# Sharing the first strip's low-part subtraction between GPSIMD and VectorE in the projection-and-select stage, with new semaphore accounting and a partly unrolled PE strip loop

A Trainium2 kernel in raw Bass, reviewed for correctness before it was run.

## The reference

~~~python
import jax, jax.numpy as jnp
from jax import lax
import numpy as np
D_MODEL = 1024
BATCH = 1
SEQ = 1024
DEPTH = 2
HEAD_DIM = 64
N_HEADS = D_MODEL // HEAD_DIM
N_HEADS_A = N_HEADS // 2
N_HEADS_B = N_HEADS - N_HEADS_A
N_HEADS_C = N_HEADS
IDX_HEADS = 16
IDX_DIM = 64
TOPK_MAX = 256
DIL_PATTERNS = ((128, 1), (512, 4), (2048, 16))
Q_BLOCK = 128
D_FF = 2816
CONV_WIDTH = 3
P_DIM = 256
ROPE_THETA = 10000.0
EPS = 1e-6
N_EVEN = (DEPTH + 1) // 2
N_ODD = DEPTH // 2
EVEN_SPLITS = (N_HEADS_A * HEAD_DIM,) * 3 + (N_HEADS_A,) + (N_HEADS_B * HEAD_DIM,) * 3 + (IDX_HEADS * IDX_DIM, IDX_DIM, IDX_HEADS)
WIN_EVEN = int(sum(EVEN_SPLITS))
WIN_ODD = 3 * N_HEADS_C * HEAD_DIM
kernel_name = "fox_dsa_dilated_hybrid_trunk"
def rmsnorm(x, g):
    xf = x.astype(jnp.float32)
    y = xf * lax.rsqrt(jnp.mean(xf * xf, axis=-1, keepdims=True) + EPS)
    return (y * g.astype(jnp.float32)).astype(x.dtype)
def rope(x, pos):
    half = x.shape[-1] // 2
    inv_freq = ROPE_THETA ** (-jnp.arange(half, dtype=jnp.float32) / half)
    ang = pos.astype(jnp.float32)[:, None] * inv_freq[None, :]
    cos = jnp.cos(ang)[None, :, None, :]
    sin = jnp.sin(ang)[None, :, None, :]
    xf = x.astype(jnp.float32)
    x1, x2 = xf[..., :half], xf[..., half:]
    return jnp.concatenate([x1 * cos - x2 * sin, x2 * cos + x1 * sin], axis=-1).astype(x.dtype)
def fox_attention(q, k, v, log_f):
    B, S, H, D = q.shape
    scale = D ** -0.5
    c = jnp.cumsum(log_f, axis=1).transpose(0, 2, 1)
    kpos = jnp.arange(S)
    def block(i):
        t0 = i * Q_BLOCK
        qb = lax.dynamic_slice_in_dim(q, t0, Q_BLOCK, axis=1)
        cb = lax.dynamic_slice_in_dim(c, t0, Q_BLOCK, axis=2)
        s = jnp.einsum('bqhd,bkhd->bhqk', qb, k, preferred_element_type=jnp.float32) * scale
        s = s + cb[..., :, None] - c[..., None, :]
        qpos = t0 + jnp.arange(Q_BLOCK)
        causal = kpos[None, :] <= qpos[:, None]
        prob = jax.nn.softmax(jnp.where(causal[None, None], s, -jnp.inf), axis=-1)
        return jnp.einsum('bhqk,bkhd->bqhd', prob.astype(v.dtype), v)
    out = lax.map(block, jnp.arange(S // Q_BLOCK))
    return out.transpose(1, 0, 2, 3, 4).reshape(B, S, H, D)
def dsa_attention(q, k, v, q_idx, k_idx, w_idx, topk):
    B, S, H, D = q.shape
    scale = D ** -0.5
    kpos = jnp.arange(S)
    gather = jax.vmap(lambda arr, idx: arr[idx])
    def block(i):
        t0 = i * Q_BLOCK
        qpos = t0 + jnp.arange(Q_BLOCK)
        qi = lax.dynamic_slice_in_dim(q_idx, t0, Q_BLOCK, axis=1)
        wi = lax.dynamic_slice_in_dim(w_idx, t0, Q_BLOCK, axis=1).astype(jnp.float32)
        qb = lax.dynamic_slice_in_dim(q, t0, Q_BLOCK, axis=1)
        logits = jnp.einsum('bqhd,bkd->bqhk', qi, k_idx, preferred_element_type=jnp.float32)
        score = jnp.einsum('bqh,bqhk->bqk', wi, jax.nn.relu(logits))
        visible = kpos[None, :] <= qpos[:, None]
        score = jnp.where(visible[None], score, -jnp.inf)
        _, sel = lax.top_k(score, topk)
        valid = sel <= qpos[None, :, None]
        ks = gather(k, sel)
        vs = gather(v, sel)
        s = jnp.einsum('bqhd,bqkhd->bhqk', qb, ks, preferred_element_type=jnp.float32) * scale
        s = jnp.where(valid[:, None], s, -jnp.inf)
        prob = jax.nn.softmax(s, axis=-1)
        return jnp.einsum('bhqk,bqkhd->bqhd', prob.astype(v.dtype), vs)
    out = lax.map(block, jnp.arange(S // Q_BLOCK))
    return out.transpose(1, 0, 2, 3, 4).reshape(B, S, H, D)
def dilated_window(q, k, v, window, dil):
    B, S, H, D = q.shape
    span = window // dil
    unit = dil * Q_BLOCK
    s_pad = -(-S // unit) * unit
    n_chunk = s_pad // unit
    scale = D ** -0.5
    def to_sub(x):
        x = jnp.pad(x, ((0, 0), (0, s_pad - S), (0, 0), (0, 0)))
        x = x.reshape(B, s_pad // dil, dil, H, D).transpose(0, 2, 1, 3, 4)
        return x.reshape(B, dil, n_chunk, Q_BLOCK, H, D)
    def with_prev(x):
        prev = jnp.pad(x, ((0, 0), (0, 0), (1, 0), (0, 0), (0, 0), (0, 0)))[:, :, :-1]
        return jnp.concatenate([prev, x], axis=3)
    qs = to_sub(q)
    kk = with_prev(to_sub(k))
    vv = with_prev(to_sub(v))
    s = jnp.einsum('brcqhd,brckhd->brchqk', qs, kk, preferred_element_type=jnp.float32) * scale
    qi = jnp.arange(Q_BLOCK)[:, None]
    kj = jnp.arange(2 * Q_BLOCK)[None, :]
    dist = qi + Q_BLOCK - kj
    band = (dist >= 0) & (dist <= span)
    before_start = (jnp.arange(n_chunk) == 0)[:, None, None] & (kj < Q_BLOCK)[None]
    mask = band[None] & ~before_start
    s = jnp.where(mask[None, None, :, None], s, -jnp.inf)
    m = jnp.max(s, axis=-1, keepdims=True)
    e = jnp.exp(s - m)
    den = jnp.sum(e, axis=-1)
    o = jnp.einsum('brchqk,brckhd->brcqhd', e, vv.astype(jnp.float32)) / den.transpose(0, 1, 2, 4, 3)[..., None]
    lse = (m[..., 0] + jnp.log(den)).transpose(0, 1, 2, 4, 3)
    o = o.reshape(B, dil, s_pad // dil, H, D).transpose(0, 2, 1, 3, 4).reshape(B, s_pad, H, D)[:, :S]
    lse = lse.reshape(B, dil, s_pad // dil, H).transpose(0, 2, 1, 3).reshape(B, s_pad, H)[:, :S]
    return o, lse
def dilated_attention(q, k, v):
    outs, lses = [], []
    for window, dil in DIL_PATTERNS:
        o, lse = dilated_window(q, k, v, window, dil)
        outs.append(o)
        lses.append(lse)
    alpha = jax.nn.softmax(jnp.stack(lses, axis=0), axis=0)
    return jnp.einsum('pbsh,pbshd->bshd', alpha, jnp.stack(outs, axis=0)).astype(q.dtype)
def even_mixer(h, w_in, b_f, qn_a, kn_a, qn_b, kn_b, w_out):
    B, S, _ = h.shape
    pos = jnp.arange(S)
    topk = min(TOPK_MAX, S // 4)
    proj = h @ w_in
    cuts = [int(c) for c in np.cumsum(EVEN_SPLITS)[:-1]]
    qa, ka, va, fa, qb, kb, vb, qi, ki, wi = jnp.split(proj, cuts, axis=-1)
    heads = lambda t, n: t.reshape(B, S, n, HEAD_DIM)
    qa = rmsnorm(heads(qa, N_HEADS_A), qn_a)
    ka = rmsnorm(heads(ka, N_HEADS_A), kn_a)
    log_f = jax.nn.log_sigmoid(fa.astype(jnp.float32) + b_f.astype(jnp.float32))
    out_a = fox_attention(qa, ka, heads(va, N_HEADS_A), log_f)
    qb = rope(rmsnorm(heads(qb, N_HEADS_B), qn_b), pos)
    kb = rope(rmsnorm(heads(kb, N_HEADS_B), kn_b), pos)
    qi = rope(qi.reshape(B, S, IDX_HEADS, IDX_DIM), pos) * (IDX_DIM ** -0.5)
    ki = rope(ki[:, :, None, :], pos)[:, :, 0, :]
    wi = wi * (IDX_HEADS ** -0.5)
    out_b = dsa_attention(qb, kb, heads(vb, N_HEADS_B), qi, ki, wi, topk)
    merged = jnp.concatenate([out_a.reshape(B, S, -1), out_b.reshape(B, S, -1)], axis=-1)
    return merged @ w_out
def odd_mixer(h, w_in, qn_c, kn_c, w_out):
    B, S, _ = h.shape
    pos = jnp.arange(S)
    q, k, v = jnp.split(h @ w_in, 3, axis=-1)
    q = rope(rmsnorm(q.reshape(B, S, N_HEADS_C, HEAD_DIM), qn_c), pos)
    k = rope(rmsnorm(k.reshape(B, S, N_HEADS_C, HEAD_DIM), kn_c), pos)
    v = v.reshape(B, S, N_HEADS_C, HEAD_DIM)
    return dilated_attention(q, k, v).reshape(B, S, -1) @ w_out
def causal_dwconv(x, w, b):
    c = x.shape[-1]
    y = lax.conv_general_dilated(x, w[:, None, :].astype(x.dtype), window_strides=(1,),
                                 padding=[(CONV_WIDTH - 1, 0)],
                                 dimension_numbers=('NWC', 'WIO', 'NWC'),
                                 feature_group_count=c)
    return y + b
def conv_ffn(h, w_gate, w_up, conv_w, conv_b, w_down):
    g = causal_dwconv(h @ w_gate, conv_w, conv_b)
    return (jax.nn.gelu(g) * (h @ w_up)) @ w_down
def setup_inputs(seed: int = 0) -> dict:
    key = jax.random.key(seed)
    ks = jax.random.split(key, 24)
    f32 = jnp.float32
    nrm = lambda k, shape, sc: jax.random.normal(k, shape, f32) * sc
    gain = lambda k, shape: 1.0 + 0.05 * jax.random.normal(k, shape, f32)
    return {
        "x": nrm(ks[0], (BATCH, SEQ, D_MODEL), 1.0),
        "p": nrm(ks[1], (DEPTH, BATCH, SEQ, P_DIM), 1.0),
        "norm_mix": gain(ks[2], (DEPTH, D_MODEL)),
        "w_in_even": nrm(ks[3], (N_EVEN, D_MODEL, WIN_EVEN), D_MODEL ** -0.5),
        "b_forget": 3.0 + 0.5 * jax.random.normal(ks[4], (N_EVEN, N_HEADS_A), f32),
        "q_norm_a": gain(ks[5], (N_EVEN, HEAD_DIM)),
        "k_norm_a": gain(ks[6], (N_EVEN, HEAD_DIM)),
        "q_norm_b": gain(ks[7], (N_EVEN, HEAD_DIM)),
        "k_norm_b": gain(ks[8], (N_EVEN, HEAD_DIM)),
        "w_in_odd": nrm(ks[9], (N_ODD, D_MODEL, WIN_ODD), D_MODEL ** -0.5),
        "q_norm_c": gain(ks[10], (N_ODD, HEAD_DIM)),
        "k_norm_c": gain(ks[11], (N_ODD, HEAD_DIM)),
        "w_out": nrm(ks[12], (DEPTH, D_MODEL, D_MODEL), 0.5 * D_MODEL ** -0.5),
        "norm_ffn": gain(ks[13], (DEPTH, D_MODEL)),
        "w_gate": nrm(ks[14], (DEPTH, D_MODEL, D_FF), D_MODEL ** -0.5),
        "w_up": nrm(ks[15], (DEPTH, D_MODEL, D_FF), D_MODEL ** -0.5),
        "conv_w": nrm(ks[16], (DEPTH, CONV_WIDTH, D_FF), CONV_WIDTH ** -0.5),
        "conv_b": nrm(ks[17], (DEPTH, D_FF), 0.02),
        "w_down": nrm(ks[18], (DEPTH, D_FF, D_MODEL), 0.5 * D_FF ** -0.5),
        "norm_ple": gain(ks[19], (DEPTH, D_MODEL)),
        "w_ple_gate": nrm(ks[20], (DEPTH, D_MODEL, D_MODEL), D_MODEL ** -0.5),
        "w_ple_proj": nrm(ks[21], (DEPTH, P_DIM, D_MODEL), 0.5 * P_DIM ** -0.5),
    }
def reference(x, p, norm_mix, w_in_even, b_forget, q_norm_a, k_norm_a, q_norm_b, k_norm_b,
              w_in_odd, q_norm_c, k_norm_c, w_out, norm_ffn, w_gate, w_up, conv_w, conv_b,
              w_down, norm_ple, w_ple_gate, w_ple_proj):
    for i in range(DEPTH):
        h = rmsnorm(x, norm_mix[i])
        j = i // 2
        if i % 2 == 0:
            x = x + even_mixer(h, w_in_even[j], b_forget[j], q_norm_a[j], k_norm_a[j],
                               q_norm_b[j], k_norm_b[j], w_out[i])
        else:
            x = x + odd_mixer(h, w_in_odd[j], q_norm_c[j], k_norm_c[j], w_out[i])
        h = rmsnorm(x, norm_ffn[i])
        x = x + conv_ffn(h, w_gate[i], w_up[i], conv_w[i], conv_b[i], w_down[i])
        gate = jax.nn.sigmoid(rmsnorm(x, norm_ple[i]) @ w_ple_gate[i])
        x = x + gate * (p[i] @ w_ple_proj[i])
    return x
_drawn_inputs = setup_inputs
def setup_inputs(seed=0):
    import zlib
    import numpy as np
    out = dict(_drawn_inputs(seed))
    spreads = {}
    factors = {'norm_mix': 4.154,
     'q_norm_a': 8.0,
     'k_norm_a': 8.0,
     'q_norm_b': 8.0,
     'k_norm_b': 8.0,
     'q_norm_c': 8.0,
     'k_norm_c': 8.0,
     'conv_b': 6.852,
     'norm_ple': 8.0}
    for name, (base, spread) in spreads.items():
        noise = np.random.default_rng([zlib.crc32(name.encode()), seed]).standard_normal(out[name].shape)
        drawn = base * np.exp(spread * noise) if base else spread * noise
        out[name] = __import__('jax').numpy.asarray(drawn.astype(out[name].dtype))
    for name, factor in factors.items():
        out[name] = (out[name] * factor).astype(out[name].dtype)
    return out
~~~

## The kernel before

This version passed the check below.

Parts that the change does not touch are left out, as marked.

~~~python
from collections import namedtuple
from contextlib import ExitStack
import numpy as np
import concourse.bass as bass
from concourse import mybir
ALU = mybir.AluOpType
ACT = mybir.ActivationFunctionType
AX_X = mybir.AxisListType.X
F32 = mybir.dt.float32
F32R = mybir.dt.float32r
BF16 = mybir.dt.bfloat16
I32 = mybir.dt.int32
P = 128
D = 1024
SEQ = 1024
NT = SEQ // P
KD = D // P
HD = 64
FF = 2816
NFB = FF // P
PD = 256
IDXH = 16
TOPK = 256
TSEL = TOPK // P
EPS = 1e-6
NEG = -1e30
DIL = ((128, 1), (512, 4), (2048, 16))
SCALE = HD ** -0.5
QA, KA, QB, KB_, QI = (512 * n for n in range(5))
PROJW = 3072
F_AT, KI_AT, WI_AT = 0, 8, 72
TAILW = 88
INDEX_SRC = [3080, 3592]
HEADS_SRC = [0, 512, 1544, 2056, 1024, 2568]
ODD_VALUES = (4, 5)
def host_tables():
# ... lines 37 to 47 left out
    fold = np.concatenate([np.tile(np.eye(HD), (2, 1)), np.zeros((P, HD))], 1)
# ... lines 49 to 57 left out
class Stage:
# ... lines 59 to 66 left out
    def sb(self, name, shape, dt=F32):
        return self.ctx.enter_context(self.nc.sbuf_tensor(f"{self.name}_{name}", shape, dt))
    def ps(self, name, shape, dt=F32):
        return self.ctx.enter_context(self.nc.psum_tensor(f"{self.name}_{name}", shape, dt))
    def sem(self, name):
        self.used.append(self.nc.alloc_semaphore(f"{self.name}_{name}"))
# ... lines 73 to 79 left out
class Feed:
# ... lines 81 to 132 left out
    def rest(self, dve, t):
        for h in range(2):
            dve.wait_ge(self.rounded, 2 * t + h + 1)
            dve.tensor_tensor(self.lo[self.part(t, h)], self.banks[t % 2][h].rearrange("p (k n) -> p k n", n=P),
                              self.hi[self.part(t, h)].bitcast(F32), ALU.subtract).then_inc(self.rested, 1)
    def ready(self, pe, t):
        pe.wait_ge(self.rested, 2 * (t + 1))
def index_projection_stage(nc, name, x, x_src, square, square_src, gain, hi, lo, strips, tails, proj, at, tail, rope):
    S = len(strips)
    CH = 4
    kc = KD // CH
    TW = 96
    half = SEQ // 2
    HALF = HD // 2
    ident = square[:, 0, :]
    with Stage(nc, name) as st:
# ... lines 149 to 170 left out
        def _(sp):
            def load(n):
                s, c = n // CH, n % CH
                if n >= 2:
                    sp.wait_ge(lo_ready, n - 1)
                sp.dma_start(raw[:, n % 2, :, :], strips[s][c * kc * P:(c + 1) * kc * P, :]
                             .rearrange("(k p) n -> p k n", p=P)).then_inc(raw_in[n % 2], 16)
# ... lines 178 to 207 left out
        def _(act):
            def split(n):
                act.wait_ge(raw_in[n % 2], 16 * (n // 2 + 1))
                act.activation(w_hi[:, n // CH, n % CH * kc:(n % CH + 1) * kc, :], raw[:, n % 2, :, :], ACT.Copy).then_inc(hi_ready, 1)
            def square(t):
                act.wait_ge(x_in[t], 16)
# ... lines 214 to 246 left out
        def _(pool):
            def low(n):
                pool.wait_ge(hi_ready, n + 1)
                part = (slice(None), n // CH, slice(n % CH * kc, (n % CH + 1) * kc), slice(0, 512))
                pool.tensor_tensor(w_lo[part], raw[:, n % 2, :, :], w_hi[part].bitcast(F32), ALU.subtract).then_inc(lo_ready, 1)
            feed.prepare(pool)
            feed.root(pool, 0)
# ... lines 254 to 265 left out
        def _(dve):
# ... lines 267 to 270 left out
            def rotate(u):
# ... lines 272 to 284 left out
                dve.tensor_tensor(o[:, :, 0, :], a[:, :, 0, :], o[:, :, 0, :], ALU.add).then_inc(copied, 1)
                dve.tensor_tensor(o[:, :, 1, :], a[:, :, 1, :], o[:, :, 1, :], ALU.subtract).then_inc(copied, 1)
            scale(0)
            scale(1)
# ... lines 289 to 291 left out
            for u in range(NT * S):
# ... lines 293 to 298 left out
                if u == 6:
                    dve.wait_ge(tail_hi, 1)
                    dve.tensor_tensor(wt_lo[:, :, 0:TAILW], raw_t[:, :, 0:TAILW], wt_hi[:, :, 0:TAILW].bitcast(F32), ALU.subtract).then_inc(tail_lo, 1)
            key = tail[:, :, KI_AT:KI_AT + HD].rearrange("p t (i d) -> p t i d", i=2)
            part = feed.xn[:, 0, 0:NT * HD].rearrange("p (t i d) -> p t i d", i=2, d=HALF)
# ... lines 304 to 310 left out
            dve.tensor_tensor(key[:, :, 0, :], key[:, :, 0, :], part[:, :, 0, :], ALU.add).then_inc(key_step, 1)
            dve.tensor_tensor(key[:, :, 1, :], key[:, :, 1, :], part[:, :, 1, :], ALU.subtract).then_inc(key_step, 1)
        @block.tensor
        def _(pe):
# ... lines 315 to 317 left out
            for u in range(NT * S):
# ... lines 319 to 323 left out
                for k in range(KD):
                    if t == 0 and k % kc == 0:
                        pe.wait_ge(lo_ready, CH * s + k // kc + 1)
                    mm = mm3(pe, acc[:, u % 4, :], hi[:, k, t * P:(t + 1) * P], lo[:, k, t * P:(t + 1) * P],
                             w_hi[:, s, k, :], w_lo[:, s, k, :], k == 0, k == KD - 1)
# ... lines 329 to 346 left out
def projection_stage(nc, name, x, gain, hi, lo, ident, strips, proj, vsplit, stats):
    S = len(strips)
    QK = S - 2
    CH = 4
    kc = KD // CH
    G = 512 // HD
    with Stage(nc, name) as st:
# ... lines 354 to 369 left out
        NQK = NT * QK
        @block.sync
        def _(sp):
            def load(n):
                s, c = n // CH, n % CH
                if n >= 2:
                    sp.wait_ge(lo_ready, n - 1)
                sp.dma_start(raw[:, n % 2, :, :], strips[s][c * kc * P:(c + 1) * kc * P, :]
                             .rearrange("(k p) n -> p k n", p=P)).then_inc(raw_in[n % 2], 16)
# ... lines 379 to 397 left out
        def _(act):
            def split(n):
                s, c = n // CH, n % CH
                act.wait_ge(raw_in[n % 2], 16 * (n // 2 + 1))
                if s >= 2:
                    act.wait_ge(filled, NT * (s - 1))
                act.activation(w_hi[:, s % 2, c * kc:(c + 1) * kc, :], raw[:, n % 2, :, :], ACT.Copy).then_inc(hi_ready, 1)
            feed.square(act, 0)
            feed.square(act, 1)
# ... lines 407 to 437 left out
        def _(pool):
            def low(n):
                s, c = n // CH, n % CH
                pool.wait_ge(hi_ready, n + 1)
                part = (slice(None), s % 2, slice(c * kc, (c + 1) * kc), slice(0, 512))
                pool.tensor_tensor(w_lo[part], raw[:, n % 2, :, :], w_hi[part].bitcast(F32), ALU.subtract).then_inc(lo_ready, 1)
            def heads_rstd(s):
                part = stats[:, :, s * G:(s + 1) * G]
# ... lines 446 to 466 left out
        def _(dve):
# ... lines 468 to 472 left out
            for u in range(NT * S):
# ... lines 474 to 481 left out
                else:
                    v = u - NQK
                    dve.wait_ge(rounded, v + 1)
                    dve.tensor_tensor(vout[:, t % 2, :, 1, :], acc[:, u % 4, :].rearrange("p (h d) -> p h d", d=HD),
                                      vout[:, t % 2, :, 0, :].bitcast(F32), ALU.subtract).then_inc(rest_done, 1)
                if s == 0 and t + 2 < NT:
                    if t + 3 < NT:
# ... lines 489 to 491 left out
        def _(pe):
            feed.turn(pe, 0)
            feed.turn(pe, 1)
            for u in range(NT * S):
# ... lines 496 to 503 left out
                for k in range(KD):
                    if t == 0 and k % kc == 0:
                        pe.wait_ge(lo_ready, CH * s + k // kc + 1)
                    mm = mm3(pe, acc[:, u % 4, :], hi[:, k, t * P:(t + 1) * P], lo[:, k, t * P:(t + 1) * P],
                             w_hi[:, s % 2, k, :], w_lo[:, s % 2, k, :], k == 0, k == KD - 1)
# ... lines 509 to 511 left out
def output_stage(nc, name, merged, hi, lo, ident, w, x, x_src=None):
    S = 2
    CH = 4
    kc = KD // CH
    with Stage(nc, name) as st:
# ... lines 517 to 527 left out
        def _(sp):
            def load(n):
                s, c = n // CH, n % CH
                if n >= 2:
                    sp.wait_ge(lo_ready, n - 1)
                sp.dma_start(raw[:, n % 2, :, :], w[c * kc * P:(c + 1) * kc * P, s * 512:(s + 1) * 512]
                             .rearrange("(k p) n -> p k n", p=P)).then_inc(raw_in[n % 2], 16)
# ... lines 535 to 541 left out
        def _(act):
            def split(n):
                s, c = n // CH, n % CH
                act.wait_ge(raw_in[n % 2], 16 * (n // 2 + 1))
                act.activation(w_hi[:, s, c * kc:(c + 1) * kc, :], raw[:, n % 2, :, :], ACT.Copy).then_inc(hi_ready, 1)
            feed.round(act, 0)
            feed.round(act, 1)
# ... lines 549 to 555 left out
        def _(pool):
            for n in range(S * CH):
                s, c = n // CH, n % CH
                pool.wait_ge(hi_ready, n + 1)
                part = (slice(None), s, slice(c * kc, (c + 1) * kc), slice(0, 512))
                pool.tensor_tensor(w_lo[part], raw[:, n % 2, :, :], w_hi[part].bitcast(F32), ALU.subtract).then_inc(lo_ready, 1)
        @block.vector
        def _(dve):
# ... lines 564 to 575 left out
        def _(pe):
            feed.turn(pe, 0)
            feed.turn(pe, 1)
            for u in range(NT * S):
# ... lines 580 to 584 left out
                for k in range(KD):
                    if t == 0 and k % kc == 0:
                        pe.wait_ge(lo_ready, CH * s + k // kc + 1)
                    mm = mm3(pe, acc[:, u % 4, :], hi[:, k, t * P:(t + 1) * P], lo[:, k, t * P:(t + 1) * P],
                             w_hi[:, s, k, :], w_lo[:, s, k, :], k == 0, k == KD - 1)
# ... lines 590 to 592 left out
def ple_stage(nc, name, x, gain, ident, p_in, w_gate, w_proj):
    KP = PD // P
    KA_ = KD + KP
    CH = KA_ // 2
    SLOTS = 6
    UNITS = [(s, 4 * g + i) for g in range(2) for s in range(2) for i in range(4)]
    TURN_AFTER = {0: 2, 1: 3, 3: 4, 5: 5, 6: 6, 7: 7}
    P_TURN_AFTER = {2: 2, 4: 3}
    with Stage(nc, name) as st:
# ... lines 602 to 620 left out
        U = len(UNITS)
        @block.sync
        def _(sp):
            def load(n):
                s, c = n // CH, n % CH
                if n >= 2:
                    sp.wait_ge(lo_ready, n - 1)
                w, at = (w_gate, 2 * c) if c < KD // 2 else (w_proj, 2 * c - KD)
                sp.dma_start(raw[:, n % 2, :, :], w[at * P:(at + 2) * P, s * 512:(s + 1) * 512]
# ... lines 630 to 642 left out
        def _(act):
            def split(n):
                s, c = n // CH, n % CH
                act.wait_ge(raw_in[n % 2], 16 * (n // 2 + 1))
                act.activation(w_hi[:, s, 2 * c:2 * c + 2, :], raw[:, n % 2, :, :], ACT.Copy).then_inc(hi_ready, 1)
            def p_round(j):
                act.wait_ge(p_turned, j + 1)
# ... lines 650 to 682 left out
        def _(pool):
            def low(n):
                s, c = n // CH, n % CH
                pool.wait_ge(hi_ready, n + 1)
                part = w_hi[:, s, 2 * c:2 * c + 2, :]
                pool.tensor_tensor(w_lo[:, s, 2 * c:2 * c + 2, :], raw[:, n % 2, :, :], part.bitcast(F32), ALU.subtract).then_inc(lo_ready, 1)
            feed.prepare(pool)
            feed.root(pool, 0)
# ... lines 691 to 702 left out
        def _(dve):
            def p_rest(j):
# ... lines 705 to 707 left out
                dve.tensor_tensor(p_lo[part].rearrange("p k (t n) -> p t k n", n=P), bank.rearrange("p (t k n) -> p t k n", t=2, k=KP),
                                  p_hi[part].rearrange("p k (t n) -> p t k n", n=P).bitcast(F32), ALU.subtract).then_inc(p_rested, 1)
            feed.scale(dve, 0)
            feed.scale(dve, 1)
# ... lines 712 to 730 left out
        def _(pe):
# ... lines 732 to 744 left out
            for i, (s, t) in enumerate(UNITS):
# ... lines 746 to 749 left out
                for k in range(KD):
                    if t == 0 and k % 2 == 0:
                        pe.wait_ge(lo_ready, CH * s + k // 2 + 1)
                    mm3(pe, ps_g[:, i % 2, :], hi[:, k, tok], lo[:, k, tok], w_hi[:, s, k, :], w_lo[:, s, k, :], k == 0, k == KD - 1)
                if t == 0:
                    pe.wait_ge(lo_ready, CH * (s + 1))
                pe.wait_ge(p_rested, t // 2 + 1 if t >= 4 else 2)
                for k in range(KP):
# ... lines 758 to 769 left out
FOX_ORDER = Order(
# ... lines 771 to 788 left out
ROPE_ORDER = Order(
# ... lines 790 to 808 left out
def attention_stage(nc, name, proj, vsplit, q_at, k_at, v_at, nh, rope, q_gain, k_gain, rstd, q_grp, k_grp,
                    masks, decay, merged, m_at, ident, fold, causal, mask_load=None):
    FOX = decay is not None
    order = FOX_ORDER if FOX else ROPE_ORDER
    ROWS, ITEMS = order.rows, order.items
    KEYS = (4, 8)
    AT = [{t: sum(s + 1 for s in rows[:i]) * P for i, t in enumerate(rows)} for rows in ROWS]
    FIRST = [it for it in ITEMS if it[0] in "qkc"]
    ROUNDED = [it for it in ITEMS if it[0] != "f"]
    DRAINED = [it for it in ITEMS if it[0] != "c"]
    N, N0, R, M, M0 = len(ITEMS), len(FIRST), len(ROUNDED), len(DRAINED), 4
    LAST_IN_BANK = [max(n for n in range(N) if n % 3 == b) for b in range(3)]
    TURNED_BEFORE = [max(DRAINED.index((c, half)) for c in "qk" for half in range(g + 1)) for g in range(2)]
    EXPS_BEFORE = ((-1, -1, 0, 0), (2, 4, 5, 6))
    AHEAD = [(g, i) for it in ITEMS for ahead, g, i in order.logits.get(it, ()) if ahead]
    BACK = [(g, k) for it in ITEMS for back, g, k in order.values.get(it, ()) if back]
    with Stage(nc, name) as st:
# ... lines 826 to 862 left out
        LOOP = nh // 2 - 1
# ... lines 864 to 1014 left out
        def _(dve):
            def rest_turn(item, b, bank):
                kind, half = item
                cols = slice(half * 512, half * 512 + 512)
                if kind == "q":
                    dve.tensor_tensor(q2[HD:P, b, cols], ring[HD:P, bank, :], q2[HD:P, b, cols].bitcast(F32), ALU.subtract).then_inc(drained, 1)
                else:
                    dve.tensor_tensor(kl[:, b, cols], ring[:, bank, :], kh[:, b, cols].bitcast(F32), ALU.subtract).then_inc(drained, 1)
            def rest_p(item, bank):
                _, g, k = item
                c = max(k - 4 * g, 0) * P
                slot = (4 * g + k) % 4
                dve.tensor_tensor(pt_lo[:, slot, c:512], ring[:, bank, c:512], pt_hi[:, slot, c:512].bitcast(F32),
                                  ALU.subtract).then_inc(drained, 1)
            def normalise(h, b, g, bank):
                dve.reciprocal(rden[:, g, :], den[:, b, g, :]).then_inc(rden_ready, 1)
# ... lines 1031 to 1191 left out
SELW = sel_at(NT)
NSEL = NT - TSEL
class FirstStrip:
# ... lines 1195 to 1213 left out
    def split(self, act, c):
        act.wait_ge(self.raw_in[c], 16)
        act.activation(self.w_hi[:, c * self.kc:(c + 1) * self.kc, :], self.raw[:, c, :, :], ACT.Copy).then_inc(self.hi_ready, 1)
def indexer_stage(nc, name, proj, tail, score, ident, first):
    T0 = TSEL
    QW = NSEL * P
    with Stage(nc, name) as st:
# ... lines 1221 to 1233 left out
        LOOP = IDXH // 2 - 1
        SC = HD ** -0.5 * IDXH ** -0.5
# ... lines 1236 to 1285 left out
        def _(dve):
            def lo_part(h, b, n):
                lo_t, hi_t = halves[n]
                dve.wait_ge(hi_done, h * 2 + (3 + n))
                dve.tensor_tensor(q2[HD:P, b, lo_t * P:hi_t * P], ps_t[0:HD, n, 0:(hi_t - lo_t) * P],
                                  q2[0:HD, b, lo_t * P:hi_t * P].bitcast(F32), ALU.subtract).then_inc(lo_done, 1)
            def body(h, b, more):
                for t in range(T0, NT):
# ... lines 1294 to 1302 left out
            for n in range(2):
                dve.wait_ge(hi_done, n + 1)
                dve.tensor_tensor(kl[0:HD, n * 512:(n + 1) * 512], ps_t[0:HD, n, :],
                                  kh[0:HD, n * 512:(n + 1) * 512].bitcast(F32), ALU.subtract).then_inc(lo_done, 1)
            dve.tensor_scalar(wi[:], tail[:, :, WI_AT:WI_AT + IDXH], SC, None, ALU.mult).then_inc(zeroed, 1)
            dve.wait_ge(zeroed, 2)
# ... lines 1309 to 1312 left out
        def _(pe):
            def turn(h, b, n):
# ... lines 1315 to 1317 left out
                pe.wait_ge(lo_done, h * 2 + (1 + n))
                pe.sem_inc(seen, 1)
                for k in range(lo_t, hi_t):
                    mm = pe.transpose(ps_t[0:HD, n, (k - lo_t) * P:(k - lo_t + 1) * P], raw[:, b, k, :], ident)
                mm.then_inc(turned, 1)
            def body(h, b, more):
                pe.wait_ge(lo_done, h * 2 + 4)
                for t in range(T0, NT):
# ... lines 1326 to 1333 left out
                    if t - T0 < 2 and more:
                        turn(h + 1, 1 - b, t - T0)
            pe.sem_inc(s_free, 2)
            for n in range(2):
                for k in range(4):
# ... lines 1339 to 1341 left out
                turn(0, 0, n)
            pe.wait_ge(dup_in, 32)
            heads(pe, body)
def project_select_stage(nc, name, hi, lo, strips, proj, vsplit, room, stats, score, mask, tail, square, decay, first):
    S = len(strips)
    QK = S - 2
    G = 512 // HD
    NB = 4
    CH = 4
    kc = KD // CH
    NH = 8
    junk, above, eq = (room[:, n * SEQ:(n + 1) * SEQ] for n in range(3))
    hits = room[:, 0:SELW // 2].bitcast(BF16)
    with Stage(nc, name) as st:
        raw = first.raw
        w_hi = [first.w_hi, st.sb("w_hi", [P, KD, 512], F32R)]
        w_lo = [first.w_lo, st.sb("w_lo", [P, KD, 512], F32R)]
        out = st.sb("out", [P, 2, 512])
        vout = st.sb("vout", [P, 2, G, 2, HD], F32R)
        square_out = st.sb("square_out", [P, NB, G, HD])
        half = st.sb("half", [P, NT, G])
        f, a, lf, before = (st.sb(n, [P, NT, NH]) for n in ("f", "a", "lf", "before"))
        bias, bits, seen = first.bias, first.bits, first.seen
        thr, cand, ok = (st.sb(n, [P, NSEL], I32) for n in ("thr", "cand", "ok"))
        cnt, sign, level, want, tmp = (st.sb(n, [P, NSEL]) for n in ("cnt", "sign", "level", "want", "tmp"))
        zeros = st.sb("zeros", [P, 1])
        acc = st.ps("acc", [P, NB, 512])
        ps_d = st.ps("d", [P, NT, NH])
        raw_in, hi_ready, lo_ready, const_in = first.raw_in, first.hi_ready, first.lo_ready, first.const_in
        stored = [st.sem(f"stored{b}") for b in range(2)]
        vstored = [st.sem(f"vstored{b}") for b in range(2)]
        filled, copied, taken, rest_done, rstd_step, half_ready = (
            st.sem(n) for n in ("filled", "copied", "taken", "rest_done", "rstd_step", "half_ready"))
        gate_ready, log_step, sums_ready, sums_done, step = (
            st.sem(n) for n in ("gate_ready", "log_step", "sums_ready", "sums_done", "step"))
        block = st.block()
        tiles = [(t, slice(sel_at(t), sel_at(t + 1)), t - TSEL) for t in range(TSEL, NT)]
        causal = mask[:, P:2 * P]
        def strip_loop(engine, body):
            with engine.Fori(0, QK // 2) as i:
                for b in range(2):
                    body(2 * i + b, b)
            for s in range(QK, S):
                body(s, s % 2)
        @block.sync
        def _(sp):
            def load(s, c):
                sp.wait_ge(lo_ready, CH * (s - 1) + c + 1)
                sp.dma_start(raw[:, c, :, :], strips[s][c * kc * P:(c + 1) * kc * P, :]
                             .rearrange("(k p) n -> p k n", p=P)).then_inc(raw_in[c], 16)
            for b in range(2):
                sp.sem_inc(stored[b], 16)
            for s in range(S):
                for t in range(NT):
                    if s + 1 < S and t % 2 == 0:
                        load(s + 1, t // 2)
                    rows = slice(t * P, (t + 1) * P)
                    if s < QK:
                        sp.wait_ge(copied, NT * s + t + 1)
                        sp.dma_start(proj[rows, s * 512:(s + 1) * 512], out[:, t % 2, :]).then_inc(stored[t % 2], 16)
                    else:
                        sp.wait_ge(rest_done, NT * (s - QK) + t + 1)
                        sp.dma_start(vsplit[rows, (s - QK) * 1024:(s - QK + 1) * 1024],
                                     vout[:, t % 2, :, :, :].bitcast(F32).rearrange("p h i d -> p (h i d)")).then_inc(vstored[t % 2], 16)
            for b in range(2):
                sp.wait_ge(stored[b], 16 * (NT // 2) * QK + 16)
                sp.wait_ge(vstored[b], 16 * (NT // 2) * (S - QK))
        @block.scalar
        def _(act):
            def split(s, b, c):
                act.wait_ge(raw_in[c], s * 16 + 16)
                if not isinstance(s, int) or s >= 2:
                    act.wait_ge(filled, NT * (s - 1) + 1)
                act.activation(w_hi[b][:, c * kc:(c + 1) * kc, :], raw[:, c, :, :], ACT.Copy).then_inc(hi_ready, 1)
            def head_unit(s, t):
                act.wait_ge(filled, NT * s + t + 1)
# ... lines 1418 to 1423 left out
            def value_unit(s, t):
                v = NT * (s - QK) + t
                act.wait_ge(filled, NT * s + t + 1)
                if v < 2:
                    act.wait_ge(stored[t % 2], 16 * (NT // 2) * QK + 16)
                else:
                    act.wait_ge(rest_done, v - 1)
# ... lines 1431 to 1434 left out
            def body(s, b):
                for t in range(NT):
                    if t % 2 == 0 and (not isinstance(s, int) or s + 1 < S):
                        split(s + 1, 1 - b, t // 2)
                    if isinstance(s, int) and s >= QK:
                        value_unit(s, t)
                    else:
                        head_unit(s, t)
            act.wait_ge(gate_ready, 1)
            act.activation(a[:], f[:], ACT.Abs).then_inc(log_step, 1)
            act.wait_ge(log_step, 1)
            act.activation(a[:], a[:], ACT.Exp, scale=-1.0).then_inc(log_step, 1)
            act.wait_ge(log_step, 2)
            act.activation(a[:], a[:], ACT.Ln, bias=1.0).then_inc(log_step, 1)
            strip_loop(act, body)
        @block.gpsimd
        def _(pool):
            def low(s, b, c):
                pool.wait_ge(hi_ready, s * CH + (c + 1))
                part = (slice(None), slice(c * kc, (c + 1) * kc), slice(0, 512))
                pool.tensor_tensor(w_lo[b][part], raw[:, c, :, :], w_hi[b][part].bitcast(F32), ALU.subtract).then_inc(lo_ready, 1)
            def rstd(s, t):
                part = stats[:, t:t + 2, s * G:(s + 1) * G]
                pool.wait_ge(taken, s * NT + (t + 2 + NB))
                pool.tensor_scalar(part, part, 1.0 / HD, EPS, ALU.mult, ALU.add).then_inc(rstd_step, 1)
                pool.wait_ge(rstd_step, s * NT + (t + 1))
                pool.tensor_tensor(part, part, half[:, 0:2, :], ALU.pow).then_inc(rstd_step, 1)
            def body(s, b):
                for t in range(NT):
                    if t % 2 == 0 and (not isinstance(s, int) or s + 1 < S):
                        low(s + 1, 1 - b, t // 2)
                    if isinstance(s, int) and s >= QK:
                        pool.wait_ge(taken, NT * s + t + (1 + NB))
                        pool.tensor_tensor(vout[:, t % 2, :, 1, :], out[:, t % 2, :].rearrange("p (h d) -> p h d", d=HD),
                                           vout[:, t % 2, :, 0, :].bitcast(F32), ALU.subtract).then_inc(rest_done, 1)
                    elif t % 2 == 1:
                        rstd(s, t - 1)
            pool.memset(half[:], -0.5).then_inc(half_ready, 1)
            for c in range(CH):
                low(0, 0, c)
            pool.wait_ge(half_ready, 1)
            for s in range(S):
                body(s, s % 2)
        @block.vector
        def _(dve):
            n = [0]
            def link(ins):
                ins.then_inc(step, 1)
                n[0] += 1
                dve.wait_ge(step, n[0])
            def tick(ins):
                ins.then_inc(step, 1)
                n[0] += 1
            dve.wait_ge(const_in, 64)
            dve.tensor_tensor(f[:], tail[:, :, F_AT:F_AT + NH], bias[:].to_broadcast([P, NT, NH]), ALU.add).then_inc(gate_ready, 1)
            link(dve.memset(zeros[:], 0.0))
            link(dve.memset(thr[:], 0))
            for t, cols, i in tiles:
                diag = slice(cols.stop - P, cols.stop)
                w = (t + 1) * P
                link(dve.tensor_tensor(score[:, diag], score[:, diag], causal, ALU.add))
                link(dve.tensor_scalar(junk[:, 0:w], score[:, cols], 0.0, 0.0, ALU.is_ge, ALU.add, accum_out=cnt[:, i:i + 1]))
            link(dve.tensor_scalar(tmp[:], cnt[:], float(TOPK), None, ALU.is_ge))
            link(dve.tensor_scalar(sign[:], tmp[:], 2.0, -1.0, ALU.mult, ALU.add))
            link(dve.tensor_scalar(want[:], seen[:], -1.0, float(2 * TOPK - 1), ALU.mult, ALU.add))
            link(dve.tensor_tensor(want[:], want[:], tmp[:], ALU.mult))
            link(dve.scalar_tensor_tensor(want[:], seen[:], float(TOPK - 1), want[:], ALU.subtract, ALU.add))
            for t, cols, i in tiles:
                diag = slice(cols.stop - P, cols.stop)
                link(dve.tensor_scalar(score[:, cols], score[:, cols], sign[:, i:i + 1], None, ALU.mult))
                link(dve.scalar_tensor_tensor(score[:, diag], causal, 4.0, score[:, diag], ALU.mult, ALU.add))
            dve.wait_ge(log_step, 3)
            link(dve.scalar_tensor_tensor(lf[:], f[:], 0.0, a[:], ALU.min, ALU.subtract))
            link(dve.memset(before[:, 0, :], 0.0))
            for t in range(1, NT):
                link(dve.tensor_tensor(before[:, t, :], before[:, t - 1, :], lf[:, t - 1, :], ALU.add))
            dve.sem_inc(sums_ready, 1)
            for k in range(31):
                bit = bits[:, k:k + 1].to_broadcast([P, NSEL])
                link(dve.tensor_tensor(cand[:], thr[:], bit, ALU.bitwise_or))
                for t, cols, i in tiles:
                    tick(dve.tensor_scalar(hits[:, cols], score[:, cols], cand[:, i:i + 1].bitcast(F32), 0.0,
                                           ALU.is_ge, ALU.add, accum_out=cnt[:, i:i + 1]))
                dve.wait_ge(step, n[0])
                link(dve.tensor_tensor(ok[:], cnt[:], want[:], ALU.is_ge))
                link(dve.tensor_tensor(ok[:], ok[:], bit, ALU.mult))
                link(dve.tensor_tensor(thr[:], thr[:], ok[:], ALU.bitwise_or))
            dve.wait_ge(sums_done, 1)
            tick(dve.tensor_scalar(decay[:], ps_d[:], -1.0 / SCALE, None, ALU.mult))
            link(dve.tensor_tensor(level[:], sign[:], thr[:].bitcast(F32), ALU.mult))
            for t, cols, i in tiles:
                w = (t + 1) * P
                diag = slice(cols.stop - P, cols.stop)
                s, at = score[:, cols], level[:, i:i + 1]
                link(dve.tensor_scalar(s, s, sign[:, i:i + 1], None, ALU.mult))
                link(dve.scalar_tensor_tensor(score[:, diag], causal, 8.0, score[:, diag], ALU.mult, ALU.add))
                tick(dve.tensor_scalar(above[:, 0:w], s, at, 0.0, ALU.is_gt, ALU.add, accum_out=cnt[:, i:i + 1]))
                link(dve.tensor_scalar(eq[:, 0:w], s, at, None, ALU.is_equal))
                link(dve.tensor_scalar(tmp[:, i:i + 1], cnt[:, i:i + 1], -1.0, float(TOPK), ALU.mult, ALU.add))
                link(dve.tensor_tensor_scan(junk[:, 0:w], eq[:, 0:w], zeros[:].to_broadcast([P, w]), 0.0, ALU.add, ALU.add))
                link(dve.scalar_tensor_tensor(junk[:, 0:w], junk[:, 0:w], tmp[:, i:i + 1], eq[:, 0:w], ALU.is_le, ALU.mult))
                link(dve.tensor_tensor(above[:, 0:w], above[:, 0:w], junk[:, 0:w], ALU.add))
                link(dve.tensor_scalar(s, above[:, 0:w], 1.0, -NEG, ALU.subtract, ALU.mult))
        @block.tensor
        def _(pe):
            def body(s, b):
                if isinstance(s, int) and s == QK:
                    pe.wait_ge(sums_ready, 1)
                    flat = lambda z: z[:].rearrange("p t h -> p (t h)")
                    pe.matmul(flat(ps_d), square[:, 1, :], flat(lf), start=True, stop=False)
                    pe.matmul(flat(ps_d), square[:, 2, :], flat(before), start=False, stop=True).then_inc(sums_done, 1)
                for t in range(NT):
                    pe.wait_ge(taken, NT * s + (t + 1))
                    for k in range(KD):
                        if t == 0 and k % kc == 0:
                            pe.wait_ge(lo_ready, s * CH + (k // kc + 1))
                        mm = mm3(pe, acc[:, t % NB, :], hi[:, k, t * P:(t + 1) * P], lo[:, k, t * P:(t + 1) * P],
                                 w_hi[b][:, k, :], w_lo[b][:, k, :], k == 0, k == KD - 1)
                    mm.then_inc(filled, 1)
            pe.sem_inc(taken, NB)
            strip_loop(pe, body)
def ffn_stage(nc, name, x, gain, hi, lo, w_gate, w_up, w_down, conv_w, conv_b, ident):
    NG = NFB // 2
    with Stage(nc, name) as st:
        cw4 = st.sb("cw4", [4 * NFB, P])
        cw = st.sb("cw", [P, 4, 32])
        raw = [st.sb(f"raw_{n}", [P, 2, 1024]) for n in "gud"]
        w_hi = [st.sb(f"w_hi_{n}", [P, 2, 1024], F32R) for n in "gud"]
        w_lo = [st.sb(f"w_lo_{n}", [P, 2, 1024], F32R) for n in "gud"]
        g = st.sb("g", [P, SEQ + P])
        c = st.sb("c", [P, 2, 512])
        act_f = st.sb("act_f", [P, 2, 512])
        a_hi = st.sb("a_hi", [P, 2, SEQ], F32R)
        a_lo = st.sb("a_lo", [P, 2, SEQ], F32R)
        ps_gu = st.ps("gu", [P, 2, 2, 512])
        ps_d = st.ps("d", [P, 4, 512])
        feed = Feed(st, x, hi, lo, [[ps_d[:, 2 * i + h, :] for h in range(2)] for i in range(2)], ident, gain,
                    xn=raw[2], junk=g[:, P:P + D])
        cw_in, cw_t, ready = st.sem("cw_in"), st.sem("cw_t"), st.sem("ready")
        raw_in = [[st.sem(f"raw_in_{n}{b}") for b in range(2)] for n in "gud"]
        w_hi_done, w_lo_done = st.sem("w_hi_done"), st.sem("w_lo_done")
        (gu_done, g_in, base_done, conv1, conv_done, gelu_done, prod_done, hi_done, lo_done, unit_free, down_done,
         added) = (st.sem(n) for n in ("gu_done", "g_in", "base_done", "conv1", "conv_done", "gelu_done", "prod_done",
                                       "hi_done", "lo_done", "unit_free", "down_done", "added"))
        block = st.block()
        @block.sync
        def _(sp):
            def load_gu(blk, b):
                for n, w in enumerate((w_gate, w_up)):
                    sp.dma_start(raw[n][:, b, :].rearrange("p (k n) -> p k n", n=P),
                                 w[:, bass.ds(blk * P, P)].rearrange("(k p) n -> p k n", p=P)).then_inc(raw_in[n][b], 16)
            def load_down(blk, b):
                sp.dma_start(raw[2][:, b, :], w_down[bass.ds(blk * P, P), :]).then_inc(raw_in[2][b], 16)
            feed.load(sp)
# ... lines 1589 to 1593 left out
            for b in range(2):
                load_down(b, b)
            with sp.Fori(0, NG - 1) as i:
                for b in range(2):
                    sp.wait_ge(w_lo_done, i * 6 + (2 * b + 2))
# ... lines 1599 to 1603 left out
        def _(act):
            def split_gu(grp, b):
                for n in range(2):
                    act.wait_ge(raw_in[n][b], grp * 16 + 16)
                    act.activation(w_hi[n][:, b, :], raw[n][:, b, :], ACT.Copy).then_inc(w_hi_done, 1)
            def split_down(grp):
                for b in range(2):
                    act.wait_ge(raw_in[2][b], grp * 16 + 16)
                    act.activation(w_hi[2][:, b, :], raw[2][:, b, :], ACT.Copy).then_inc(w_hi_done, 1)
            def unit(grp, b, half):
                u = 4 * grp + (2 * b + half)
# ... lines 1615 to 1669 left out
        def _(pool):
            def low(k):
                n, b = (k % 2, k // 2) if k < 4 else (2, k - 4)
                pool.wait_ge(w_hi_done, k + 1)
                pool.tensor_tensor(w_lo[n][:, b, :], raw[n][:, b, :], w_hi[n][:, b, :].bitcast(F32), ALU.subtract).then_inc(w_lo_done, 1)
            feed.prepare(pool)
            for t in range(3):
# ... lines 1677 to 1684 left out
        def _(dve):
            def low(grp, k):
                n, b = (k % 2, k // 2) if k < 4 else (2, k - 4)
                dve.wait_ge(w_hi_done, grp * 6 + (k + 1))
                if isinstance(grp, int) and (grp, k) == (1, 0):
                    dve.wait_ge(w_lo_done, 6)
                dve.tensor_tensor(w_lo[n][:, b, :], raw[n][:, b, :], w_hi[n][:, b, :].bitcast(F32), ALU.subtract).then_inc(w_lo_done, 1)
            def unit(grp, b, half):
                u = 4 * grp + (2 * b + half)
# ... lines 1694 to 1704 left out
                dve.wait_ge(hi_done, u + 1)
                dve.tensor_tensor(a_lo[:, b, cols], act_f[:, half, :], a_hi[:, b, cols].bitcast(F32), ALU.subtract).then_inc(lo_done, 1)
            def body(grp, last):
                for b in range(2):
# ... lines 1709 to 1803 left out
def trunk(nc, a, out):
    tiles = lambda ap: ap.rearrange("(t p) c -> p t c", p=P)
    proj = nc.dram_tensor("proj", (SEQ, PROJW), F32, kind="Internal").ap()
    vsplit = nc.dram_tensor("vsplit", (SEQ, 2 * D), F32, kind="Internal").ap()
    Stage.used.clear()
    with Stage(nc, "k") as top:
# ... lines 1810 to 1813 left out
        for layer in range(2):
            L = f"l{layer}"
# ... lines 1816 to 1877 left out
NAMES = ["x", "p", "norm_mix", "w_in_even", "b_forget", "q_norm_a", "k_norm_a", "q_norm_b", "k_norm_b",
         "w_in_odd", "q_norm_c", "k_norm_c", "w_out", "norm_ffn", "w_gate", "w_up", "conv_w", "conv_b",
         "w_down", "norm_ple", "w_ple_gate", "w_ple_proj"]
def kernel(**inputs):
# ... lines 1882 to 1886 left out
    aps = {n[3:]: nc.dram_tensor(n, v.shape, mybir.dt.from_np(v.dtype), kind="ExternalInput").ap() for n, v in arrays.items()}
    out = nc.dram_tensor("out", (1, SEQ, D), F32, kind="ExternalOutput").ap()
# ... lines 1889 to 1892 left out
~~~

## The change

At the start of `project_select_stage`, TensorE waits while GPSIMD forms the four low parts of strip 0 one after another. The change gives chunks 1 and 3 to VectorE, which signals them on a new semaphore `first_lo`, and leaves chunks 0 and 2 on GPSIMD. GPSIMD then adds 2 to `lo_ready`, so that every later count stays as it was. TensorE runs strips 0 and 1 outside its loop so that strip 0 can wait on the two semaphores alternately.

~~~diff
--- before.py
+++ after.py
@@ -1371,10 +1371,10 @@
         stored = [st.sem(f"stored{b}") for b in range(2)]
         vstored = [st.sem(f"vstored{b}") for b in range(2)]
         filled, copied, taken, rest_done, rstd_step, half_ready = (
             st.sem(n) for n in ("filled", "copied", "taken", "rest_done", "rstd_step", "half_ready"))
-        gate_ready, log_step, sums_ready, sums_done, step = (
-            st.sem(n) for n in ("gate_ready", "log_step", "sums_ready", "sums_done", "step"))
+        gate_ready, log_step, sums_ready, sums_done, step, first_lo = (
+            st.sem(n) for n in ("gate_ready", "log_step", "sums_ready", "sums_done", "step", "first_lo"))
         block = st.block()
         tiles = [(t, slice(sel_at(t), sel_at(t + 1)), t - TSEL) for t in range(TSEL, NT)]
         causal = mask[:, P:2 * P]
         def strip_loop(engine, body):
@@ -1469,11 +1469,13 @@
                                            vout[:, t % 2, :, 0, :].bitcast(F32), ALU.subtract).then_inc(rest_done, 1)
                     elif t % 2 == 1:
                         rstd(s, t - 1)
             pool.memset(half[:], -0.5).then_inc(half_ready, 1)
-            for c in range(CH):
+            for c in range(0, CH, 2):
                 low(0, 0, c)
             pool.wait_ge(half_ready, 1)
+            pool.wait_ge(first_lo, 2)
+            pool.sem_inc(lo_ready, 2)
             for s in range(S):
                 body(s, s % 2)
         @block.vector
         def _(dve):
@@ -1484,8 +1486,13 @@
                 dve.wait_ge(step, n[0])
             def tick(ins):
                 ins.then_inc(step, 1)
                 n[0] += 1
+            for m in range(2):
+                c = 2 * m + 1
+                dve.wait_ge(hi_ready, c + 1)
+                part = (slice(None), slice(c * kc, (c + 1) * kc), slice(0, 512))
+                dve.tensor_tensor(w_lo[0][part], raw[:, c, :, :], w_hi[0][part].bitcast(F32), ALU.subtract).then_inc(first_lo, 1)
             dve.wait_ge(const_in, 64)
             dve.tensor_tensor(f[:], tail[:, :, F_AT:F_AT + NH], bias[:].to_broadcast([P, NT, NH]), ALU.add).then_inc(gate_ready, 1)
             link(dve.memset(zeros[:], 0.0))
             link(dve.memset(thr[:], 0))
@@ -1546,14 +1553,24 @@
                 for t in range(NT):
                     pe.wait_ge(taken, NT * s + (t + 1))
                     for k in range(KD):
                         if t == 0 and k % kc == 0:
-                            pe.wait_ge(lo_ready, s * CH + (k // kc + 1))
+                            c = k // kc
+                            if isinstance(s, int) and s == 0:
+                                pe.wait_ge(first_lo if c % 2 else lo_ready, c // 2 + 1)
+                            else:
+                                pe.wait_ge(lo_ready, s * CH + (c + 1))
                         mm = mm3(pe, acc[:, t % NB, :], hi[:, k, t * P:(t + 1) * P], lo[:, k, t * P:(t + 1) * P],
                                  w_hi[b][:, k, :], w_lo[b][:, k, :], k == 0, k == KD - 1)
                     mm.then_inc(filled, 1)
             pe.sem_inc(taken, NB)
-            strip_loop(pe, body)
+            for b in range(2):
+                body(b, b)
+            with pe.Fori(0, QK // 2 - 1) as i:
+                for b in range(2):
+                    body(2 * i + (b + 2), b)
+            for s in range(QK, S):
+                body(s, s % 2)
 def ffn_stage(nc, name, x, gain, hi, lo, w_gate, w_up, w_down, conv_w, conv_b, ident):
     NG = NFB // 2
     with Stage(nc, name) as st:
         cw4 = st.sb("cw4", [4 * NFB, P])
~~~

## The check

The check is the build for the chip, then a run in the instruction-level simulator with its race detector on. The run must end, and the outputs must be finite and agree with the reference within bounds. The ways it can end:

A. it passes
B. a data race: two accesses to the same memory (SBUF, PSUM or DRAM) that nothing orders, a PSUM bank conflict among them
C. a semaphore race: a wait that different increments can meet, or an increment or clear that is not ordered with a wait and can change what the wait sees
D. deadlock or hang: instructions wait on each other for ever, whether the build finds the cycle, the simulator stops, or the run times out
E. NaN or inf turns up in an output or on the way
F. wrong values: finite, but they differ from the reference by more than the check allows
G. a read of memory that was never written or still holds another tile's data, or an access out of bounds
H. the build refuses the kernel: no space, an operand or instruction that the hardware rules do not allow, or a check of the builder such as low-precision accumulation
I. the chip stops the program with an error

## The review, before the run

**`lo_ready` in strip 0 (least trusted).** Three increments now make up the first four counts. `low(0, 0, 0)` and `low(0, 0, 2)` each add 1 when they complete, and `pool.sem_inc(lo_ready, 2)` adds 2.

Before the `sem_inc`, GPSIMD waits on `half_ready` (its memset, issued before the lows) and on `first_lo` (VectorE's work). Neither shows that the two lows have finished. No `pool.wait_ge(lo_ready, 2)` stands there.

The Trainium skill's PSUM page says that semaphore operations run on the sequencer, which waits only for earlier instructions to be dispatched. A standalone increment with no covering wait or explicit drain in front of it is therefore no completion signal.

The timing favours the bad order. `hi_ready` comes from `FirstStrip.split` and needs nothing from this stage, so both engines can start together. Each subtraction covers 2 × 512 fp32 elements per partition with two inputs. The skill's GPSIMD page measures such an add at about half VectorE's speed. VectorE can finish chunks 1 and 3 while GPSIMD still works on chunk 2.

With `low(0, 0, 0)` done and `low(0, 0, 2)` running, `lo_ready` goes 1 → 3. TensorE's `wait_ge(lo_ready, 2)` for c = 2 then passes, and `mm3` reads `w_lo[0][:, 4:6, :]` while it is being written. If neither low is done, the +2 alone meets the wait for 1. That wait also guards SP's `load(1, 0)`, which overwrites `raw[:, 0]`, an input of `low(0, 0, 0)`.

So the same wait can be met by different increments. Elsewhere the kernel guards this. The FFN stage makes VectorE wait for `w_lo_done` 6 before it takes over that semaphore, and `dve.sem_inc(sums_ready, 1)` follows a `link`, which waits. The only defence is a model in which a `sem_inc` retires behind earlier work on its engine.

**`first_lo`.** VectorE alone increments it, in order. TensorE waits for 1 at c = 1 and 2 at c = 3; GPSIMD waits for 2. Safe.

**`raw` reuse.** `load(1, 1)` waits only for `lo_ready` 2, which no longer names chunk 1. It is issued at t = 2, after `copied` reached 2. That follows `filled`, hence TensorE's waits on `first_lo` 1 and 2. VectorE's reads of `raw[:, 1]` and `raw[:, 3]` are ordered through that chain. Safe.

**`w_lo[0]` rewrite in strip 2.** `low(2, 0, c)` follows `hi_ready`. ACT's split behind it waits for `filled` ≥ 9, so strip 0 has been read. GPSIMD has also waited for VectorE's writes. Safe.

**Totals.** `lo_ready` gets 2 + 2 + 5 × 4 = 24, as before. TensorE's last wait is 5 × 4 + 4 = 24.

**TensorE loop.** S = 6 and QK = 4. Strips 0 and 1 are static, `Fori(0, 1)` runs 2 and 3, then 4 and 5 are static. The buffer parity holds. `c` is set where it is used.

**Deadlock.** VectorE waits for `hi_ready` 2 and 4, which the first strip's four splits supply. GPSIMD's wait on VectorE closes no cycle.

**Shapes, dtypes, numerics.** The operands are the same slices GPSIMD used, all starting at partition 0. VectorE already writes F32R by subtraction elsewhere. The arithmetic is unchanged. No new SBUF or PSUM is allocated; one semaphore is added.

**VectorE's `step` count.** The two new instructions signal `first_lo` only, so `n[0]` stays right.

Chances: A 31%, B 12%, C 49%, D 2%, E 1%, F 2%, G 1%, H 2%, I 0%.

Forecast: C

## The result

The version failed with a semaphore race.

~~~text
SemaphoreRace: Pool (I-3179) increments semaphore 105:l0w_lo_ready from 2 to 4 and is not ordered after SP (I-1904)'s wait for it >= 1, which can be met by Pool (I-3174) (incremented it to 1) and also by this update: on hardware the wait may pass after either.
~~~

## The repair

A later version passed the same check. Against the failing version:

~~~diff
--- before.py
+++ after.py
@@ -1380,19 +1380,22 @@
         def strip_loop(engine, body):
             with engine.Fori(0, QK // 2) as i:
                 for b in range(2):
                     body(2 * i + b, b)
             for s in range(QK, S):
                 body(s, s % 2)
         @block.sync
         def _(sp):
             def load(s, c):
-                sp.wait_ge(lo_ready, CH * (s - 1) + c + 1)
+                if s == 1:
+                    sp.wait_ge(first_lo if c % 2 else lo_ready, c // 2 + 1)
+                else:
+                    sp.wait_ge(lo_ready, CH * (s - 1) + c - 1)
                 sp.dma_start(raw[:, c, :, :], strips[s][c * kc * P:(c + 1) * kc * P, :]
                              .rearrange("(k p) n -> p k n", p=P)).then_inc(raw_in[c], 16)
             for b in range(2):
                 sp.sem_inc(stored[b], 16)
             for s in range(S):
                 for t in range(NT):
                     if s + 1 < S and t % 2 == 0:
                         load(s + 1, t // 2)
                     rows = slice(t * P, (t + 1) * P)
@@ -1467,20 +1470,18 @@
                         pool.wait_ge(taken, NT * s + t + (1 + NB))
                         pool.tensor_tensor(vout[:, t % 2, :, 1, :], out[:, t % 2, :].rearrange("p (h d) -> p h d", d=HD),
                                            vout[:, t % 2, :, 0, :].bitcast(F32), ALU.subtract).then_inc(rest_done, 1)
                     elif t % 2 == 1:
                         rstd(s, t - 1)
             pool.memset(half[:], -0.5).then_inc(half_ready, 1)
             for c in range(0, CH, 2):
                 low(0, 0, c)
             pool.wait_ge(half_ready, 1)
-            pool.wait_ge(first_lo, 2)
-            pool.sem_inc(lo_ready, 2)
             for s in range(S):
                 body(s, s % 2)
         @block.vector
         def _(dve):
             n = [0]
             def link(ins):
                 ins.then_inc(step, 1)
                 n[0] += 1
                 dve.wait_ge(step, n[0])
@@ -1552,19 +1553,19 @@
                     pe.matmul(flat(ps_d), square[:, 2, :], flat(before), start=False, stop=True).then_inc(sums_done, 1)
                 for t in range(NT):
                     pe.wait_ge(taken, NT * s + (t + 1))
                     for k in range(KD):
                         if t == 0 and k % kc == 0:
                             c = k // kc
                             if isinstance(s, int) and s == 0:
                                 pe.wait_ge(first_lo if c % 2 else lo_ready, c // 2 + 1)
                             else:
-                                pe.wait_ge(lo_ready, s * CH + (c + 1))
+                                pe.wait_ge(lo_ready, s * CH + (c - 1))
                         mm = mm3(pe, acc[:, t % NB, :], hi[:, k, t * P:(t + 1) * P], lo[:, k, t * P:(t + 1) * P],
                                  w_hi[b][:, k, :], w_lo[b][:, k, :], k == 0, k == KD - 1)
                     mm.then_inc(filled, 1)
             pe.sem_inc(taken, NB)
             for b in range(2):
                 body(b, b)
             with pe.Fori(0, QK // 2 - 1) as i:
                 for b in range(2):
                     body(2 * i + (b + 2), b)
~~~

## Which parts matter

Each of these was run through the same check:

- only the part of the repair at lines 1389 to 1389 (from `sp.wait_ge(lo_ready, CH * (s - 1) + c + 1)`) of the failing version: failed with a semaphore race, as before
- only the part of the repair at lines 1476 to 1477 (from `pool.wait_ge(first_lo, 2)`) of the failing version: deadlocked ("DeadlockException: Deadlock detected! / simulate(): machine quiescent with 65 timeline(s) still parked — deadlock: /   core 0 I-1930: parked on SemWait { wait: SyncWait { sync_type: semaphore, id: 124, ant_name: Some("l0in_copied"), wait_mode: sem_ge_imm, wait_value: Some(9), wait_reg: None }, receive_overhead_ns: 0 }")
- only the part of the repair at lines 1561 to 1561 (from `pe.wait_ge(lo_ready, s * CH + (c + 1))`) of the failing version: failed with a semaphore race, as before
- the repair without its part at lines 1389 to 1389 (from `sp.wait_ge(lo_ready, CH * (s - 1) + c + 1)`) of the failing version: passed the check
- the repair without its part at lines 1476 to 1477 (from `pool.wait_ge(first_lo, 2)`) of the failing version: failed with a semaphore race, as before
- the repair without its part at lines 1561 to 1561 (from `pe.wait_ge(lo_ready, s * CH + (c + 1))`) of the failing version: deadlocked ("DeadlockException: Deadlock detected! / simulate(): machine quiescent with 65 timeline(s) still parked — deadlock: /   core 0 I-1930: parked on SemWait { wait: SyncWait { sync_type: semaphore, id: 124, ant_name: Some("l0in_copied"), wait_mode: sem_ge_imm, wait_value: Some(9), wait_reg: None }, receive_overhead_ns: 0 }")

## Why

**The fault.** `pool.sem_inc(lo_ready, 2)` adds to a semaphore whose earlier counts come from the completions of `low(0, 0, 0)` and `low(0, 0, 2)`. Between the two lows and it GPSIMD waits only for `half_ready` (its memset) and for `pool.wait_ge(first_lo, 2)` (VectorE's two subtractions). Neither shows that a low has finished, or that a waiter on `lo_ready` has passed.

The message fits this by count. The two lows raise `lo_ready` to 1 and 2, and the extra increment raises it "from 2 to 4". SP's wait for `>= 1` is `load(1, 0)`, since `CH * (s - 1) + c + 1` is 4·0 + 0 + 1. That wait is meant to say that `low(0, 0, 0)` has finished with `raw[:, 0]`. An increment of 2 meets it as well, and nothing puts the increment after the wait. In the simulated run both lows had counted before the increment (it started from 2), so the checker objects to the missing order and not to a value read wrongly in that run.

TensorE's `pe.wait_ge(first_lo if c % 2 else lo_ready, c // 2 + 1)` at c = 2 has the same weakness. With `low(0, 0, 2)` still running, 1 + 2 = 3 meets its wait for 2. The tool's message gives one report, and it does not name this wait.

**What removes it.** The repair drops `pool.wait_ge(first_lo, 2)` and `pool.sem_inc(lo_ready, 2)`. Every increment of `lo_ready` then belongs to a finished low, in GPSIMD's order. This is a cure, because each count again names a chunk. With those two lines kept and the rest of the repair applied, the race remains.

Removing them alone deadlocks, because strip 0 now gives 2 counts and not 4:

- TensorE, strip 1, t = 0, waits at c = 2 for 4 + 3 = 7. This comes before that tile's `mm.then_inc(filled, 1)`.
- GPSIMD has given 2 counts for strip 0 and, in its trip for strip 0, 4 for strip 1, which makes 6. The seventh would be `low(2, 0, 0)`, first in its trip for strip 1, and that waits for `hi_ready` 9.
- ScalarE would give `hi_ready` 9 in `split(2, 0, 0)`, but before that activation it waits for `filled` ≥ 9. Count 9 is the increment that TensorE has not reached.

SP, in strip 1 at t = 0, has passed `load(2, 0)` and stands at `copied` ≥ 9, which is the wait that the tool prints. The changed TensorE line, `s * CH + (c - 1)`, lowers the waits by the two lost counts and breaks this cycle. The repair without that line deadlocks in the same way.

**What is not needed.** The SP change at line 1389 is not needed: the repair without it passes. The old SP waits are then two counts later than necessary for strips 2 to 5, which is stricter and closes no cycle. For strip 1 the old `load(1, 1)` no longer names VectorE's chunk. SP's wait for `copied` 2, which stands earlier in its code, covers that read through `filled` and TensorE's waits on `first_lo`. Applied alone, the SP change leaves the race, since its wait for chunk 0 is still `lo_ready` ≥ 1.

**Not settled.** Keeping the numbering and inserting `pool.wait_ge(lo_ready, 2)` before the `sem_inc` would order the increment after both lows. Whether the checker accepts that is not run.

## On a chip

It could do harm on a chip: the Trainium skill's PSUM page says that semaphore operations run on the sequencer, which waits only for earlier engine instructions to be dispatched, so the +2 can land while a low is in flight. TensorE could then read part of `w_lo[0]` before it is written, or SP could overwrite `raw[:, 0]` while it is being read. No run on a chip is shown, and how often the timing would allow it is not known.

## The review in hindsight

The review was right in both letter and cause. The deciding step was to ask what the waits in front of the bare increment prove: "Neither shows that the two lows have finished. No `pool.wait_ge(lo_ready, 2)` stands there." It then named the wait that the tool reported: "the +2 alone meets the wait for 1. That wait also guards SP's `load(1, 0)`".

It did not let the unchanged totals settle the matter. The total of 24 was correct, and the fault lay in which event each count stood for.

Its clearance of `load(1, 1)`, by way of `copied`, `filled` and `first_lo`, agrees with the run of the repair without the SP change, which passed with that same wait.

It left A at 31% on the chance that the checker treats a `sem_inc` as retiring behind earlier work on its engine. The result rules that defence out for this check. No real flaw shows in the argument.

## What to carry to other kernels

When work moves to another engine and a bare semaphore increment is added to keep later counts unchanged, check what that increment is ordered after; a right total is not enough. A standalone `sem_inc` is no completion signal for earlier work on its engine unless a wait or an explicit drain in front of it covers that work, and it may meet a lower wait that was meant for one particular instruction. If the extra increment is dropped, renumber every wait that depended on it: here a single unadjusted TensorE wait turned the race into a deadlock, while SP waits left two counts high still passed.
